# Layer-0 output projection: weight load split into pieces with a semaphore each, and contraction order rearranged to match

A Trainium2 kernel in raw Bass, reviewed for correctness before it was run.

## The reference

~~~python
import math
import jax, jax.numpy as jnp
from jax import lax
import numpy as np
D_MODEL = 1024
BATCH = 1
SEQ = 1024
DEPTH = 2
DEC_BATCH = 8
DEC_SEQ = 16
PAST_LEN = 1024
CHUNK = 64
N_EVEN = (DEPTH + 1) // 2
N_ODD = DEPTH // 2
EPS = 1e-6
CONV_W = 4
NEG_INF = -1e30
LRU_WIDTH = D_MODEL // 2
LRU_HEADS = 8
LRU_BLOCK = LRU_WIDTH // LRU_HEADS
LRU_C = 8.0
HEAD_DIM = 64
ATT_HEADS = (D_MODEL // 2) // HEAD_DIM
ATT_KV_HEADS = 2
ATT_GROUP = ATT_HEADS // ATT_KV_HEADS
WINDOW = 128
ROT_DIM = HEAD_DIM // 4
ROPE_THETA = 500000.0
ATT_WIDTH = ATT_HEADS * HEAD_DIM
KV_WIDTH = ATT_KV_HEADS * HEAD_DIM
EVEN_IN = 2 * LRU_WIDTH + ATT_WIDTH + 2 * KV_WIDTH + ATT_WIDTH
EVEN_MIX = LRU_WIDTH + ATT_WIDTH
EVEN_SPLITS = (LRU_WIDTH, 2 * LRU_WIDTH, 2 * LRU_WIDTH + ATT_WIDTH,
               2 * LRU_WIDTH + ATT_WIDTH + KV_WIDTH, 2 * LRU_WIDTH + ATT_WIDTH + 2 * KV_WIDTH)
GDN_DK = 128
GDN_DV = 128
GDN_HEADS = D_MODEL // GDN_DV
GDN_KW = GDN_HEADS * GDN_DK
GDN_VW = GDN_HEADS * GDN_DV
GDN_CONV_CH = 2 * GDN_KW + GDN_VW
ODD_IN = GDN_CONV_CH + GDN_VW + 2 * GDN_HEADS
ODD_SPLITS = (GDN_CONV_CH, GDN_CONV_CH + GDN_VW, GDN_CONV_CH + GDN_VW + GDN_HEADS)
kernel_name = "hybrid_streaming_encoder_step"
def rms_norm(x, g):
    xf = x.astype(jnp.float32)
    y = xf * lax.rsqrt(jnp.mean(xf * xf, axis=-1, keepdims=True) + EPS)
    return (y * g.astype(jnp.float32)).astype(x.dtype)
def l2_normalize(x):
    return x * lax.rsqrt(jnp.sum(x * x, axis=-1, keepdims=True) + EPS)
def modulate(c, mod_w, mod_b):
    mod = jnp.dot(jax.nn.silu(c), mod_w) + mod_b
    shift, scale, gate = jnp.split(mod, 3, axis=-1)
    return shift[:, None], scale[:, None], gate[:, None]
def causal_dwconv(u, buf, w):
    t = u.shape[1]
    ext = jnp.concatenate([buf.astype(u.dtype), u], axis=1)
    y = ext[:, 0:t] * w[0]
    for j in range(1, CONV_W):
        y = y + ext[:, j:j + t] * w[j]
    return y, ext[:, t:]
def partial_rope(x, pos):
    half = ROT_DIM // 2
    inv = ROPE_THETA ** (-(jnp.arange(half, dtype=jnp.float32) * 2.0 / ROT_DIM))
    ang = pos.astype(jnp.float32)[:, None] * inv[None, :]
    cos = jnp.cos(ang)[None, :, None, :]
    sin = jnp.sin(ang)[None, :, None, :]
    xf = x.astype(jnp.float32)
    x1 = xf[..., :half]
    x2 = xf[..., half:ROT_DIM]
    out = jnp.concatenate([x1 * cos - x2 * sin, x2 * cos + x1 * sin, xf[..., ROT_DIM:]], axis=-1)
    return out.astype(x.dtype)
def rg_lru(x, h0, w_a, b_a, w_x, b_x, lam):
    bsz, t, _ = x.shape
    xf = x.astype(jnp.float32)
    xb = xf.reshape(bsz, t, LRU_HEADS, LRU_BLOCK)
    r = jax.nn.sigmoid(jnp.einsum('bthi,hij->bthj', xb, w_a.astype(jnp.float32)).reshape(bsz, t, LRU_WIDTH) + b_a)
    i = jax.nn.sigmoid(jnp.einsum('bthi,hij->bthj', xb, w_x.astype(jnp.float32)).reshape(bsz, t, LRU_WIDTH) + b_x)
    log_a = -LRU_C * r * jax.nn.softplus(-lam.astype(jnp.float32))
    a = jnp.exp(log_a)
    gated_x = jnp.sqrt(-jnp.expm1(2.0 * log_a)) * (i * xf)
    def combine(lhs, rhs):
        a_l, b_l = lhs
        a_r, b_r = rhs
        return a_l * a_r, a_r * b_l + b_r
    a_cum, h_zero = lax.associative_scan(combine, (a, gated_x), axis=1)
    h = h_zero + a_cum * h0.astype(jnp.float32)[:, None]
    return h.astype(x.dtype), h[:, -1].astype(x.dtype)
def sink_window_attention(q, k, v, k_past, v_past, n_past_valid, sinks):
    bsz, t = q.shape[:2]
    cb = min(CHUNK, t)
    nb = t // cb
    m = WINDOW + cb
    k_ext = jnp.concatenate([k_past.astype(k.dtype), k], axis=1)
    v_ext = jnp.concatenate([v_past.astype(v.dtype), v], axis=1)
    idx = jnp.arange(nb)[:, None] * cb + jnp.arange(m)[None, :]
    kb = jnp.take(k_ext, idx, axis=1)
    vb = jnp.take(v_ext, idx, axis=1)
    qb = q.reshape(bsz, nb, cb, ATT_KV_HEADS, ATT_GROUP, HEAD_DIM)
    s = jnp.einsum('bnqhgd,bnmhd->bnhgqm', qb, kb,
                   preferred_element_type=jnp.float32) * (HEAD_DIM ** -0.5)
    valid = idx >= (WINDOW - n_past_valid)
    s = jnp.where(valid[None, :, None, None, None, :], s, NEG_INF)
    sink = sinks.astype(jnp.float32).reshape(ATT_KV_HEADS, ATT_GROUP)[None, None, :, :, None, None]
    mx = jnp.maximum(jnp.max(s, axis=-1, keepdims=True), sink)
    p = jnp.exp(s - mx)
    p = p / (jnp.sum(p, axis=-1, keepdims=True) + jnp.exp(sink - mx))
    o = jnp.einsum('bnhgqm,bnmhd->bnqhgd', p.astype(v.dtype), vb)
    return o.reshape(bsz, t, ATT_WIDTH)
def unit_lower_inverse(a, n):
    t = jnp.broadcast_to(jnp.eye(n, dtype=a.dtype), a.shape)
    p = -a
    n_steps = (n - 1).bit_length()
    for step in range(n_steps):
        t = t + jnp.matmul(t, p)
        if step + 1 < n_steps:
            p = jnp.matmul(p, p)
    return t
def gated_delta_rule(q, k, v, g, beta, s0):
    bsz, t, h, _ = q.shape
    dv = v.shape[-1]
    cb = min(CHUNK, t)
    nc = t // cb
    def chunks(a):
        a = a.reshape(bsz, nc, cb, h, -1)
        return jnp.transpose(a, (1, 0, 3, 2, 4))
    qc, kc, vc = chunks(q), chunks(k), chunks(v)
    gc = chunks(g[..., None])[..., 0]
    bc = chunks(beta[..., None])[..., 0]
    gcum = jnp.cumsum(gc, axis=-1)
    strict = jnp.tril(jnp.ones((cb, cb), dtype=bool), -1)
    incl = jnp.tril(jnp.ones((cb, cb), dtype=bool))
    diff = gcum[..., :, None] - gcum[..., None, :]
    decay_strict = jnp.where(strict, jnp.exp(jnp.where(strict, diff, 0.0)), 0.0)
    decay_incl = jnp.where(incl, jnp.exp(jnp.where(incl, diff, 0.0)), 0.0)
    k_beta = kc * bc[..., None]
    a_mat = jnp.einsum('nbhid,nbhjd->nbhij', k_beta, kc) * decay_strict
    t_mat = unit_lower_inverse(a_mat, cb)
    w = jnp.matmul(t_mat, k_beta * jnp.exp(gcum)[..., None])
    u = jnp.matmul(t_mat, vc * bc[..., None])
    qk = jnp.einsum('nbhid,nbhjd->nbhij', qc, kc) * decay_incl
    def step(state, inp):
        q_i, k_i, w_i, u_i, qk_i, g_i = inp
        v_new = u_i - jnp.einsum('bhck,bhkv->bhcv', w_i, state)
        o_i = (jnp.einsum('bhck,bhkv->bhcv', q_i * jnp.exp(g_i)[..., None], state)
               + jnp.einsum('bhcj,bhjv->bhcv', qk_i, v_new))
        g_last = g_i[..., -1:]
        k_dec = k_i * jnp.exp(g_last - g_i)[..., None]
        state = state * jnp.exp(g_last)[..., None] + jnp.einsum('bhck,bhcv->bhkv', k_dec, v_new)
        return state, o_i
    s_final, o = lax.scan(step, s0, (qc, kc, w, u, qk, gcum))
    o = jnp.transpose(o, (1, 0, 3, 2, 4)).reshape(bsz, t, h, dv)
    return o, s_final
def even_layer(x, c, conv_buf, h0, k_past, v_past, n_past_valid, pos0,
               mod_w, mod_b, norm_pre, norm_post, w_in, conv_w, conv_b,
               w_a, b_a, w_x, b_x, lam, sinks, w_out):
    bsz, t, _ = x.shape
    shift, scale, gate = modulate(c, mod_w, mod_b)
    hmod = rms_norm(x, norm_pre) * (1.0 + scale) + shift
    u = jnp.dot(hmod, w_in)
    x_a, g_a, q, k, v, g_b = jnp.split(u, EVEN_SPLITS, axis=-1)
    xc, new_buf = causal_dwconv(x_a, conv_buf, conv_w)
    h, h_last = rg_lru(xc + conv_b, h0, w_a, b_a, w_x, b_x, lam)
    y_a = h * jax.nn.silu(g_a)
    pos = pos0 + jnp.arange(t, dtype=jnp.int32)
    q = partial_rope(q.reshape(bsz, t, ATT_HEADS, HEAD_DIM), pos)
    k = partial_rope(k.reshape(bsz, t, ATT_KV_HEADS, HEAD_DIM), pos)
    v = v.reshape(bsz, t, ATT_KV_HEADS, HEAD_DIM)
    y_b = sink_window_attention(q, k, v, k_past, v_past, n_past_valid, sinks) * jax.nn.silu(g_b)
    y = jnp.dot(jnp.concatenate([y_a, y_b], axis=-1), w_out)
    x = x + gate * rms_norm(y, norm_post)
    return x, new_buf, h_last, k, v
def odd_layer(x, c, conv_buf, s0, mod_w, mod_b, norm_pre, norm_post, w_in,
              conv_w, a_log, dt_bias, head_norm, w_out):
    bsz, t, _ = x.shape
    shift, scale, gate = modulate(c, mod_w, mod_b)
    hmod = rms_norm(x, norm_pre) * (1.0 + scale) + shift
    u = jnp.dot(hmod, w_in)
    qkv, z, b, a = jnp.split(u, ODD_SPLITS, axis=-1)
    qkv_c, new_buf = causal_dwconv(qkv, conv_buf, conv_w)
    qkv_c = jax.nn.silu(qkv_c).astype(jnp.float32)
    q, k, v = jnp.split(qkv_c, (GDN_KW, 2 * GDN_KW), axis=-1)
    q = l2_normalize(q.reshape(bsz, t, GDN_HEADS, GDN_DK)) * (GDN_DK ** -0.5)
    k = l2_normalize(k.reshape(bsz, t, GDN_HEADS, GDN_DK))
    v = v.reshape(bsz, t, GDN_HEADS, GDN_DV)
    beta = jax.nn.sigmoid(b.astype(jnp.float32))
    g = -jnp.exp(a_log.astype(jnp.float32)) * jax.nn.softplus(a.astype(jnp.float32) + dt_bias)
    o, s_new = gated_delta_rule(q, k, v, g, beta, s0.astype(jnp.float32))
    o = rms_norm(o, head_norm) * jax.nn.silu(z.reshape(bsz, t, GDN_HEADS, GDN_DV).astype(jnp.float32))
    y = jnp.dot(o.reshape(bsz, t, GDN_VW).astype(x.dtype), w_out)
    x = x + gate * rms_norm(y, norm_post)
    return x, new_buf, s_new.astype(x.dtype)
def setup_inputs(seed: int = 0) -> dict:
    key = jax.random.key(seed)
    ks = iter(jax.random.split(key, 48))
    f32 = jnp.float32
    def nrm(shape, scale):
        return jax.random.normal(next(ks), shape, f32) * scale
    x_prompt = nrm((BATCH, SEQ, D_MODEL), 1.0)
    x_sample = nrm((DEC_BATCH, DEC_SEQ, D_MODEL), 1.0)
    state_lru_conv = nrm((N_EVEN, DEC_BATCH, CONV_W - 1, LRU_WIDTH), 1.0)
    state_lru_h = nrm((N_EVEN, DEC_BATCH, LRU_WIDTH), 0.5)
    cache_swa_k = nrm((N_EVEN, DEC_BATCH, WINDOW, ATT_KV_HEADS, HEAD_DIM), 1.0)
    cache_swa_v = nrm((N_EVEN, DEC_BATCH, WINDOW, ATT_KV_HEADS, HEAD_DIM), 1.0)
    state_gdn_conv = nrm((N_ODD, DEC_BATCH, CONV_W - 1, GDN_CONV_CH), 1.0)
    state_gdn_s = nrm((N_ODD, DEC_BATCH, GDN_HEADS, GDN_DK, GDN_DV), GDN_DK ** -0.5)
    c_prompt = nrm((BATCH, D_MODEL), 1.0)
    c_sample = nrm((DEC_BATCH, D_MODEL), 1.0)
    ev_mod_w = nrm((N_EVEN, D_MODEL, 3 * D_MODEL), 0.2 * D_MODEL ** -0.5)
    ev_mod_b = nrm((N_EVEN, 3 * D_MODEL), 0.02)
    ev_norm_pre = 1.0 + nrm((N_EVEN, D_MODEL), 0.02)
    ev_norm_post = 1.0 + nrm((N_EVEN, D_MODEL), 0.02)
    ev_w_in = nrm((N_EVEN, D_MODEL, EVEN_IN), D_MODEL ** -0.5)
    lru_conv_w = nrm((N_EVEN, CONV_W, LRU_WIDTH), CONV_W ** -0.5)
    lru_conv_b = nrm((N_EVEN, LRU_WIDTH), 0.02)
    lru_w_a = nrm((N_EVEN, LRU_HEADS, LRU_BLOCK, LRU_BLOCK), LRU_BLOCK ** -0.5)
    lru_b_a = nrm((N_EVEN, LRU_WIDTH), 0.02)
    lru_w_x = nrm((N_EVEN, LRU_HEADS, LRU_BLOCK, LRU_BLOCK), LRU_BLOCK ** -0.5)
    lru_b_x = nrm((N_EVEN, LRU_WIDTH), 0.02)
    u_lam = jax.random.uniform(next(ks), (N_EVEN, LRU_WIDTH), f32, 0.9, 0.999)
    lru_lambda = jnp.log(u_lam) - jnp.log1p(-u_lam)
    swa_sinks = nrm((N_EVEN, ATT_HEADS), 1.0)
    ev_w_out = nrm((N_EVEN, EVEN_MIX, D_MODEL), EVEN_MIX ** -0.5)
    od_mod_w = nrm((N_ODD, D_MODEL, 3 * D_MODEL), 0.2 * D_MODEL ** -0.5)
    od_mod_b = nrm((N_ODD, 3 * D_MODEL), 0.02)
    od_norm_pre = 1.0 + nrm((N_ODD, D_MODEL), 0.02)
    od_norm_post = 1.0 + nrm((N_ODD, D_MODEL), 0.02)
    od_w_in = nrm((N_ODD, D_MODEL, ODD_IN), D_MODEL ** -0.5)
    gdn_conv_w = nrm((N_ODD, CONV_W, GDN_CONV_CH), CONV_W ** -0.5)
    gdn_a_log = jnp.log(jax.random.uniform(next(ks), (N_ODD, GDN_HEADS), f32, 1.0, 16.0))
    dt = jnp.exp(jax.random.uniform(next(ks), (N_ODD, GDN_HEADS), f32, math.log(1e-3), math.log(1e-1)))
    gdn_dt_bias = dt + jnp.log(-jnp.expm1(-dt))
    gdn_head_norm = 1.0 + nrm((N_ODD, GDN_DV), 0.02)
    od_w_out = nrm((N_ODD, GDN_VW, D_MODEL), GDN_VW ** -0.5)
    return {
        'x_prompt': x_prompt, 'x_sample': x_sample,
        'state_lru_conv': state_lru_conv, 'state_lru_h': state_lru_h,
        'cache_swa_k': cache_swa_k, 'cache_swa_v': cache_swa_v,
        'state_gdn_conv': state_gdn_conv, 'state_gdn_s': state_gdn_s,
        'c_prompt': c_prompt, 'c_sample': c_sample,
        'ev_mod_w': ev_mod_w, 'ev_mod_b': ev_mod_b, 'ev_norm_pre': ev_norm_pre, 'ev_norm_post': ev_norm_post,
        'ev_w_in': ev_w_in, 'lru_conv_w': lru_conv_w, 'lru_conv_b': lru_conv_b,
        'lru_w_a': lru_w_a, 'lru_b_a': lru_b_a, 'lru_w_x': lru_w_x, 'lru_b_x': lru_b_x,
        'lru_lambda': lru_lambda, 'swa_sinks': swa_sinks, 'ev_w_out': ev_w_out,
        'od_mod_w': od_mod_w, 'od_mod_b': od_mod_b, 'od_norm_pre': od_norm_pre, 'od_norm_post': od_norm_post,
        'od_w_in': od_w_in, 'gdn_conv_w': gdn_conv_w, 'gdn_a_log': gdn_a_log, 'gdn_dt_bias': gdn_dt_bias,
        'gdn_head_norm': gdn_head_norm, 'od_w_out': od_w_out,
    }
def reference(x_prompt, x_sample, state_lru_conv, state_lru_h, cache_swa_k, cache_swa_v,
              state_gdn_conv, state_gdn_s, c_prompt, c_sample,
              ev_mod_w, ev_mod_b, ev_norm_pre, ev_norm_post, ev_w_in, lru_conv_w, lru_conv_b,
              lru_w_a, lru_b_a, lru_w_x, lru_b_x, lru_lambda, swa_sinks, ev_w_out,
              od_mod_w, od_mod_b, od_norm_pre, od_norm_post, od_w_in, gdn_conv_w, gdn_a_log,
              gdn_dt_bias, gdn_head_norm, od_w_out):
    xp, xs = x_prompt, x_sample
    bp = xp.shape[0]
    lru_conv_p, lru_conv_s, lru_h_p, lru_h_s = [], [], [], []
    swa_k_p, swa_k_s, swa_v_p, swa_v_s = [], [], [], []
    gdn_conv_p, gdn_conv_s, gdn_s_p, gdn_s_s = [], [], [], []
    for layer in range(DEPTH):
        if layer % 2 == 0:
            e = layer // 2
            ew = (ev_mod_w[e], ev_mod_b[e], ev_norm_pre[e], ev_norm_post[e], ev_w_in[e],
                  lru_conv_w[e], lru_conv_b[e], lru_w_a[e], lru_b_a[e], lru_w_x[e], lru_b_x[e],
                  lru_lambda[e], swa_sinks[e], ev_w_out[e])
            zero_buf = jnp.zeros((bp, CONV_W - 1, LRU_WIDTH), xp.dtype)
            zero_h = jnp.zeros((bp, LRU_WIDTH), xp.dtype)
            zero_kv = jnp.zeros((bp, WINDOW, ATT_KV_HEADS, HEAD_DIM), xp.dtype)
            xp, buf_p, h_p, k_p, v_p = even_layer(xp, c_prompt, zero_buf, zero_h, zero_kv, zero_kv, 0, 0, *ew)
            xs, buf_s, h_s, k_s, v_s = even_layer(xs, c_sample, state_lru_conv[e], state_lru_h[e],
                                                  cache_swa_k[e], cache_swa_v[e], WINDOW, PAST_LEN, *ew)
            lru_conv_p.append(buf_p)
            lru_conv_s.append(buf_s)
            lru_h_p.append(h_p)
            lru_h_s.append(h_s)
            swa_k_p.append(k_p[:, -WINDOW:])
            swa_v_p.append(v_p[:, -WINDOW:])
            swa_k_s.append(k_s)
            swa_v_s.append(v_s)
        else:
            o = layer // 2
            ow = (od_mod_w[o], od_mod_b[o], od_norm_pre[o], od_norm_post[o], od_w_in[o],
                  gdn_conv_w[o], gdn_a_log[o], gdn_dt_bias[o], gdn_head_norm[o], od_w_out[o])
            zero_buf = jnp.zeros((bp, CONV_W - 1, GDN_CONV_CH), xp.dtype)
            zero_s = jnp.zeros((bp, GDN_HEADS, GDN_DK, GDN_DV), jnp.float32)
            xp, buf_p, st_p = odd_layer(xp, c_prompt, zero_buf, zero_s, *ow)
            xs, buf_s, st_s = odd_layer(xs, c_sample, state_gdn_conv[o], state_gdn_s[o], *ow)
            gdn_conv_p.append(buf_p)
            gdn_conv_s.append(buf_s)
            gdn_s_p.append(st_p)
            gdn_s_s.append(st_s)
    return (xp, xs,
            jnp.stack(lru_conv_p), jnp.stack(lru_conv_s),
            jnp.stack(lru_h_p), jnp.stack(lru_h_s),
            jnp.stack(swa_k_p), jnp.stack(swa_k_s),
            jnp.stack(swa_v_p), jnp.stack(swa_v_s),
            jnp.stack(gdn_conv_p), jnp.stack(gdn_conv_s),
            jnp.stack(gdn_s_p), jnp.stack(gdn_s_s))
_drawn_inputs = setup_inputs
def setup_inputs(seed=0):
    import zlib
    import numpy as np
    out = dict(_drawn_inputs(seed))
    spreads = {}
    factors = {'ev_norm_pre': 2.755,
     'ev_norm_post': 8.0,
     'lru_b_a': 8.0,
     'lru_b_x': 7.57,
     'swa_sinks': 8.0,
     'od_norm_post': 8.0,
     'gdn_head_norm': 8.0}
    for name, (base, spread) in spreads.items():
        noise = np.random.default_rng([zlib.crc32(name.encode()), seed]).standard_normal(out[name].shape)
        drawn = base * np.exp(spread * noise) if base else spread * noise
        out[name] = __import__('jax').numpy.asarray(drawn.astype(out[name].dtype))
    for name, factor in factors.items():
        out[name] = (out[name] * factor).astype(out[name].dtype)
    return out
~~~

## The kernel before

This version passed the check below.

Parts that the change does not touch are left out, as marked.

~~~python
from contextlib import ExitStack
import numpy as np
import concourse.bass as bass
from concourse import mybir
F32 = mybir.dt.float32
ALU = mybir.AluOpType
ACT = mybir.ActivationFunctionType
AX = mybir.AxisListType
P = 128
D = 1024
KT = D // P
SEQ, NS, DS = 1024, 8, 16
NT = SEQ // P + 1
TOK = NT * P
NC = TOK // 3
LW = 512
LM = LW // P
H = 8
HD = 64
TAPS = 4
PRE = TAPS - 1
UW = PRE + SEQ + NS * (PRE + DS)
UC = UW - PRE
US = PRE + SEQ
EPS = 1e-6
LN4 = float(np.log(4.0))
NEG = -1e30
WIN = 128
def wait(eng, sem, value):
    eng.wait_ge(sem, value)
    if not isinstance(value, int):
        eng.sem_inc(PASSED[eng.engine], 1)
PASSED = {}
TURN_BANK = (6, 7, 5, 6)
BA_GROUPS = 6
BA_PARTS = ((2, 0, 0, NC), (2, 64, NC, 2 * NC), (3, 0, 2 * NC, 5 * NC // 2), (3, 64, 5 * NC // 2, TOK))
TURNED = {(4, 1): 0, (5, 0): 1, (5, 1): 2, (6, 0): 3, (6, 1): 4, (7, 0): 5, (7, 1): 6, (8, 1): 7}
NORMED = {3: (0, 1), 4: (2, 3), 5: (4, 5), 6: (6,), 7: (7,), 8: (8,)}
HELD = 4
GROUPS, GB = 12, 9
ORDER = (1, 0, 2, 3)
UPPER = 8
SAMPLE_DVE = {"kqs": 1, "r": 2, "vn": 3, "vm": 4, "o": 5, "state": 6}
SAMPLE_MM = {"kqs": 1, "turn": 2, "tr": 3, "o": 4, "kv": 5}
ACT_STEP = {"c_th": 1, "sp_ln": 2, "ba_ln": 3, "rows_ready": 4, "ca_exp": 5}
DVE_STEP = {"mod_zero0": 1, "sc_ready": 2, "l_const": 3, "mod_zero1": 4, "columns1": 5, "gl_ready": 6,
            "ca_arg": 7, "ca_ready": 8}
X_PIECES = ((0, 1), (1, 3), (3, 6), (6, 9))
SLOTS = ([3, 3, 2, 3, 2, 3, 2, 3] + [3, 3] + [3, 3]
         + [2, 2] + [2, 2, 2] * 2 + [2, 2, 3] * 3 + [2, 2, 2] + [2, 2, 4]
         + [4, 4, 4])
TAIL = len(SLOTS) - 4
def _spans():
    assert sum(SLOTS) == GROUPS * 8
    ends = [sum(SLOTS[:p + 1]) for p in range(len(SLOTS))]
    return list(zip([0] + ends, ends))
SPANS = _spans()
def products(p):
    for i in range(*SPANS[p]):
        if i < UPPER:
            yield 0, GROUPS * 8 - UPPER + i
        else:
            yield 1, i - UPPER
def ended(p):
    return [(dh, j // 8) for dh, j in products(p) if j % 8 == 7] if p >= 0 else []
EARLY = (0, 1, 2, 3, 8)
LATE = (4, 5, 6, 7)
FIRST = 3
def shares(p):
    if p >= FIRST:
        for i in range(2 * (p - FIRST), 2 * (p - FIRST) + 2):
            yield divmod(i, KT - 1)
assert 2 * (len(SLOTS) - FIRST) == 2 * len(EARLY) * (KT - 1)
SLOT_OF = {g: p for p in range(len(SLOTS)) for dh, g in ended(p) if dh}
TANH = {SLOT_OF[2] + TAPS + 1: 0, SLOT_OF[5] + TAPS + 1: 1, len(SLOTS) - 1: 2}
assert SLOT_OF[8] + TAPS <= len(SLOTS) - 1
class Count:
    def __init__(self, eng, sem):
        self.eng, self.sem, self.n = eng, sem, 0
        self.last = sem, 0
    def mark(self, ins):
        self.n += 1
        self.last = self.sem, self.n
        return ins.then_inc(self.sem, 1)
    def tell(self, ins, sem, value):
        self.last = sem, value
        return ins.then_inc(sem, 1)
    def sync(self):
        wait(self.eng, *self.last)
def tiles(n, body):
    for i in range(n):
        body(i)
def nine(body):
    for t in range(NT):
        body(t, t % 2, t // 2)
def past(t, n):
    return not isinstance(t, int) or t >= n
def bc(ap, axis, n):
    a = ap.unsqueeze(axis)
    shape = list(a.shape)
    shape[axis] = n
    return a.broadcast_to(shape)
def encoder(nc, I, O):
    ctx = ExitStack()
    with ctx:
        sem_made = {}
        def sem(name):
            if name not in sem_made:
                sem_made[name] = ctx.enter_context(nc.semaphore(name))
            return sem_made[name]
        ARENA = 53200
        mem = ctx.enter_context(nc.sbuf_tensor("mem", [P, ARENA], F32))
        psum = ctx.enter_context(nc.psum_tensor("psum", [P, 8, 512], F32))
        at = [0]
        def take(*shape):
            n = int(np.prod(shape))
            ap = mem[:, at[0]:at[0] + n]
            at[0] += n
            assert at[0] <= ARENA, at[0]
            if len(shape) > 1:
                names = "abcd"[:len(shape)]
                ap = ap.rearrange(f"p ({' '.join(names)}) -> p {' '.join(names)}",
                                  **{k: s for k, s in zip(names[1:], shape[1:])})
            return ap
        HT = take(KT, TOK)
        YT = take(KT, TOK)
        ident = take(P)
        gate = take(2, D)
        modT = take(16, 9)
        npre = take(2, KT)
        scT = take(KT, 32)
        stat = take(16)
        halfneg = take(8)
        fixed_end = at[0]
        X = take(NT, D)
        x_end = at[0]
        def tok(ap, t):
            return ap[:, :, bass.ds(t * P, P)]
        wout_at = at[0]
        wout = take(KT, D)
        at[0] += 2 * D
        xh = take(2, D)
# ... lines 143 to 153 left out
        UA = take(LM, UW)
# ... lines 155 to 179 left out
        SS = take(8, 2 * WIN)
        PT = take(2, 4, P)
# ... lines 182 to 186 left out
        CV = take(3, UW)
# ... lines 188 to 192 left out
        RR, VN, QE, SP = take(P), take(P), take(P), take(P)
# ... lines 194 to 201 left out
        EE = take(NT, P)
        UM = take(NT - 1, P)
        kd_at = at[0]
        KD, VB, EQ, YF = take(NT, P), take(NT, P), take(NT, P), take(NT, P)
        XW = take(NT - 1, 64)
        SS1 = take(NS, P)
        VM = take(2, P)
        KQS = take(2, P)
# ... lines 210 to 214 left out
        CA = take(4, NT, H)
        EG = take(H, 16)
        MU = take(2, P)
        CW = take(3 * H, TAPS)
# ... lines 219 to 222 left out
        OO = VB
        at[0] = s1_at
        Z, Z1 = take(2, TOK), take(2, TOK)
        assert at[0] <= wout_at + KT * D
        at[0] = wout_at + KT * D
        wba = take(KT, 40)
        reset = take(TOK)
        nega, dtb, GL = take(1), take(1), take(16)
        assert at[0] <= wout_at + KT * D + 2 * D
        Z2, GR = take(2, TOK), take(3, TOK)
        assert at[0] <= hc_at
        w1out = [w.rearrange("p k c -> p (k c)") for w in wr]
        otmp1 = w1out.pop()
        w1out += [t[:, i, 0:D] for i in range(3) for t in (CV, U1)][:5]
        oj1 = U1[:, 2, 0:D]
        at[0] = ee_at
        XT = take(2, D)
        assert at[0] <= kd_at
        PART = HT.rearrange("p k t -> p (k t)").rearrange("p (t d) -> p t d", d=D)
        x1_dram = nc.dram_tensor("x1_dram", (P, NT, D), F32, kind="Internal").ap()
        row_dram = nc.dram_tensor("row_dram", (H, TOK), F32, kind="Internal").ap()
        eg_dram = nc.dram_tensor("eg_dram", (H, 16), F32, kind="Internal").ap()
        block = ctx.enter_context(nc.Block())
        B = lambda b: psum[:, b, :]
        @block.sync
        def _(sp):
            PASSED[sp.engine] = sem("sp_passed")
            for ap, name in ((ident, "ident"), (cT, "cT"), (npre, "npre")):
                sp.dma_start(ap, I[name]).then_inc(sem("const_in"), 16)
            def mod_rows(l):
                sp.wait_ge(sem("dve_step"), DVE_STEP[f"mod_zero{l}"])
                sp.dma_start(modb[0:9], I["modb"][l:l + 1, :].broadcast_to([9, 3 * D])
                             ).then_inc(sem("modb_in"), 16)
                for g in range(4):
                    sp.dma_start(fold[32 * g:32 * g + 9], I["ident"][0:9, 0:9]
                                 ).then_inc(sem("modb_in"), 16)
                for g in range(4):
                    sp.dma_start(sel[32 * g:32 * g + 9], I["sel"]).then_inc(sem("modb_in"), 16)
                sp.dma_start(npost, I["npost"][l:l + 1, :].broadcast_to([P, D])
                             ).then_inc(sem("modb_in"), 16)
            def mod_loads(l, n):
                if n >= 2:
                    sp.wait_ge(sem("mod_mm"), 6 * l + n - 1)
                sp.dma_start(mw[l][:, n % 2], I["modw"][l, n]).then_inc(sem(f"mw_in{n % 2}"), 16)
            for q, (a, b) in enumerate(X_PIECES):
                sp.dma_start(X[:, a:b], I["x"][:, a:b]).then_inc(sem(f"x_in{q}"), 16)
            for n in range(2):
                mod_loads(0, n)
            mod_rows(0)
            for n in range(2, 4):
                mod_loads(0, n)
            for c in range(2):
                sp.dma_start(w0[:, c], I["w0"][c]).then_inc(sem(f"w0_in{c}"), 16)
            for n in range(4, 6):
                mod_loads(0, n)
            sp.dma_start(wqkv, I["wqkv"]).then_inc(sem("wqkv_in"), 16)
            for c in (2, 3):
                sp.wait_ge(sem("xa_mm"), 3 * (c - 1))
                sp.dma_start(w0[:, c % 2], I["w0"][c]).then_inc(sem(f"w0_in{c % 2}"), 16)
            sp.wait_ge(sem("xa_mm"), 9)
            sp.dma_start(w0[:, 0], I["w0"][4]).then_inc(sem("w0_in0"), 16)
            sp.wait_ge(sem("mod_done"), 1)
            sp.wait_ge(sem("n_tp"), NT)
            for ap, name in ((cw0, "cw0"), (gbias, "gbias"), (lam, "lam"), (h0, "h0")):
                sp.dma_start(ap, I[name]).then_inc(sem("lru_in"), 16)
            for m in range(LM):
                sp.dma_start(UA[:, m, US:].rearrange("p (s u) -> p s u", s=NS)[:, :, 0:PRE],
                             I["cs0"][:, m]).then_inc(sem("lru_in"), 16)
            for m in range(LM):
                if m:
                    sp.wait_ge(sem("l_mm"), 6 * m)
                sp.dma_start(gw, I["gw"][m]).then_inc(sem("gw_in"), 16)
                for q in range(2):
                    if m == 0 and q == 0:
                        continue
                    if m == 0:
                        sp.wait_ge(sem("xa_mm"), 12)
                    else:
                        sp.wait_ge(sem("g_mm"), 6 * m + 3 * q - 3)
                    sp.dma_start(w0[:, q], I["w0"][m * 2 + 4 + q]).then_inc(sem(f"w0_in{q}"), 16)
            sp.wait_ge(sem("xc_ready"), LM)
            sp.wait_ge(sem("hist0"), 2 * LM)
            sp.dma_start(amask, I["amask"]).then_inc(sem("att_in"), 16)
            sp.dma_start(rope, I["rope"]).then_inc(sem("att_in"), 16)
            sp.dma_start(kc, I["kc"]).then_inc(sem("att_in"), 16)
            sp.dma_start(vc, I["vc"]).then_inc(sem("att_in"), 16)
            sp.dma_start(sinkP, I["sinkP"].broadcast_to([P, 8])).then_inc(sem("att_in"), 16)
            sp.dma_start(sinkS, I["sinkS"]).then_inc(sem("att_in"), 16)
            sp.dma_start(O["cb0"], cb0).then_inc(sem("out0"), 16)
            sp.wait_ge(sem("l_y"), LM)
            sp.dma_start(O["hc"], hc).then_inc(sem("out0"), 16)
            sp.dma_start(smask.rearrange("p s k -> p (s k)"),
                         I["smask"].broadcast_to([P, NS * 2 * WIN])).then_inc(sem("att_in"), 16)
            wo_d = 6
            sp.wait_ge(sem("g_mm"), 6 * LM)
            sp.dma_start(wout[:, wo_d:], I["wout"][0, :, wo_d:]).then_inc(sem("wout_in"), 16)
            for q, t in enumerate((7, 8)):
                sp.wait_ge(sem("rope_done"), t + 1)
                sp.dma_start(O["kout"][q], QK[:, 8:10]).then_inc(sem("kout"), 16)
            for q, t in enumerate((7, 8)):
                sp.dma_start(O["vout"][q], V[:, t + 1]).then_inc(sem("out0"), 16)
            sp.wait_ge(sem("qkv_mm"), NT)
            sp.dma_start(wout[:, 0:wo_d], I["wout"][0, :, 0:wo_d]).then_inc(sem("wout_in"), 16)
            sp.wait_ge(sem("wout_in"), 32)
            mod_loads(1, 0)
            mod_loads(1, 1)
            sp.wait_ge(sem("o_ev"), NT)
            sp.wait_ge(sem("out0"), 64)
            sp.wait_ge(sem("kout"), 32)
            mod_rows(1)
            for ap, name in ((wba, "wba"), (reset[0:H], "reset"), (nega[0:H], "alog"), (dtb[0:H], "dtb")):
                sp.dma_start(ap, I[name]).then_inc(sem("ba_in"), 16)
            for n in range(2, 6):
                mod_loads(1, n)
            def weights(h, m):
                sp.dma_start(wr[m], I["w1"][h * 4 + m]).then_inc(sem(f"w1_in{m}"), 16)
            def keep(t):
                sp.wait_ge(sem("x1_done"), t + 1)
                sp.dma_start(x1_dram[:, t], X[:, t]).then_inc(sem("x1_out0" if t < HELD else "x1_out1"), 16)
            for t in range(3):
                keep(t)
            sp.wait_ge(sem("mod_ev"), 12)
            for m in ORDER[:2]:
                weights(0, m)
            for t in range(3, NT - 1):
                keep(t)
            sp.wait_ge(sem("out_mm"), NT)
            for m in ORDER[2:]:
                weights(0, m)
            keep(NT - 1)
            sp.wait_ge(sem("mod_done"), 2)
            sp.wait_ge(sem("n_tp"), 2 * NT)
            sp.wait_ge(sem("x1_out0"), 16 * HELD)
            sp.wait_ge(sem("x1_out1"), 16 * (NT - HELD))
            for ap, src in ((MU, I["maskU"][:, :, 1]), (M8, I["mask8"]), (CW, I["cw1"]), (HN, I["hn"])):
                sp.dma_start(ap, src).then_inc(sem("l1_in"), 16)
            for q in range(4):
                r = slice(32 * q, 32 * q + 32)
                sp.dma_start(LMc[r], I["lmask"][0:32, 0:5, 0:32]).then_inc(sem("l1_in"), 16)
                sp.dma_start(IDc[r], I["ident"][0:32, 0:32]).then_inc(sem("l1_in"), 16)
            def history(h):
                for i in range(3):
                    sp.dma_start(U1[:, i, US:].rearrange("p (s u) -> p s u", s=NS)[:, :, 0:PRE],
                                 I["cs1"][:, bass.ds(h * 3 + ORDER[i], 1)]
                                 .rearrange("p a s u -> p (a s) u")).then_inc(sem("cs_in"), 16)
            history(0)
            sp.wait_ge(sem("act_step"), ACT_STEP["rows_ready"])
            sp.dma_start(row_dram, GR[0:H, 1]).then_inc(sem("rows_out"), 16)
            sp.dma_start(eg_dram, GL[0:H]).then_inc(sem("rows_out"), 16)
            sp.wait_ge(sem("rows_out"), 32)
            sp.wait_ge(sem("col_tr"), 1)
            sp.dma_start(EG.rearrange("p h g -> p (h g)"),
                         eg_dram.rearrange("(a h) g -> a (h g)", a=1).broadcast_to([P, H * 16])
                         ).then_inc(sem("l1_in"), 16)
            def rows(h):
                sp.dma_start(EE.rearrange("p c t -> p (c t)"),
                             row_dram[bass.ds(h, 1)].broadcast_to([P, TOK])
                             ).then_inc(sem("rowb_in"), 16)
            rows(0)
            for i in range(3):
                sp.wait_ge(sem("pj_mm"), 3 * i + 3)
                weights(1, ORDER[i])
            def head(h, ahead):
                if not (isinstance(h, int) and h == 0):
                    sp.wait_ge(sem("ss_out"), 16 * h)
                sp.dma_start(SS1, I["gs"][bass.ds(h, 1)].rearrange("a p s v -> p (a s) v")
                             ).then_inc(sem("ss_in"), 16)
                if not ahead:
                    sp.wait_ge(sem("pj_mm"), 12 * H - 3)
                    for k in range(KT):
                        if k in (3, 5, 7):
                            sp.wait_ge(sem("s1_ready"), 3 * H + (k - 7) // 2)
                        sp.dma_start(w1out[k], I["wout"][1, :, k]
                                     ).then_inc(sem("wout1_in" if k < KT - 1 else "wout_in"), 16)
                    sp.wait_ge(sem("hist1"), 6 * H)
                    sp.dma_start(O["cb1"], CB1).then_inc(sem("out1"), 16)
                if ahead:
                    sp.wait_ge(sem("s1_ready"), 3 * h + 3)
                    history(h + 1)
                    sp.wait_ge(sem("pj_mm"), 12 * h + 12)
                    weights(h + 1, 3)
                    sp.wait_ge(sem("eq_ready"), 3 * h + 3)
                    rows(h + 1)
                for i in range(3):
                    if ahead > 1:
                        sp.wait_ge(sem("pj_mm"), 12 * h + 3 * i + 15)
                        weights(h + 2, ORDER[i])
                    if i == 1:
                        sp.wait_ge(sem("sample_dve"), 6 * h + SAMPLE_DVE["state"])
                        sp.dma_start(O["ss"][bass.ds(h, 1)].rearrange("a p s v -> p (a s) v"), SS1
                                     ).then_inc(sem("ss_out"), 16)
                sp.wait_ge(sem("st_ready"), 8 * h + 8)
                sp.dma_start(O["sp"][bass.ds(h, 1)].rearrange("a p v -> p (a v)"), SP
                             ).then_inc(sem("sp_out"), 16)
            for h in range(H - 2):
                head(h, 2)
            head(H - 2, 1)
            def residual(i):
                if i >= 2:
                    sp.wait_ge(sem(f"y_out{i % 2}"), 16 * (i // 2))
                sp.dma_start(XT[:, i % 2], x1_dram[:, (EARLY + LATE)[i]]).then_inc(sem(f"xt_in{i % 2}"), 16)
            head(H - 1, 0)
            sp.wait_ge(sem("eq_ready"), 3 * H)
            sp.wait_ge(sem("w_ev"), 6 * H)
            residual(0)
            for i, t in enumerate(EARLY + LATE):
# ... lines 429 to 438 left out
        def _(pool):
# ... lines 440 to 443 left out
            def norm(l, t, slot):
                T = l * NT + t
# ... lines 446 to 568 left out
        def _(pe):
            PASSED[pe.engine] = sem("pe_passed")
            def mm(*a, **k):
                return pe.matmul(*a, **k)
            def tr(out, in_, n=P):
                return pe.transpose(out, in_, ident[0:n, 0:n])
            def mod_chunk(l, n, slot, turn, bank):
                pe.wait_ge(sem(f"mw_in{slot}"), 16 * (3 * l + 1) + 16 * turn)
                if l and n >= 2:
                    pe.wait_ge(sem("mod_ev"), 6 * l - 1 + n)
                for k in range(KT):
                    r = slice(32 * (k % 4), 32 * (k % 4) + 32)
                    i = mm(B(bank)[r], scT[:, k], mw[l][:, slot, k], start=(k < 4), stop=(k >= 4))
                i.then_inc(sem("mod_mm"), 1)
            def mod_turn():
                for j in range(16):
                    i = tr(B(4 + j // 4)[:, (j % 4) * P:(j % 4 + 1) * P], modrow[:, j * P:(j + 1) * P])
                i.then_inc(sem("mod_tr"), 1)
            def gate_turn(w, bank):
                for n in range(2):
                    i = mm(B(bank + n), sel[:, w], modrow[:, 2 * D + n * 512:2 * D + (n + 1) * 512],
                           start=True, stop=True)
                i.then_inc(sem("gate_mm"), 1)
            def norm(l, t, slot):
                pe.wait_ge(sem("n_xh"), l * NT + t + 1)
                if past(t, 2):
                    pe.wait_ge(sem("n_ev"), l * NT + t - 1)
                elif l:
                    pe.wait_ge(sem("dve_step"), DVE_STEP["columns1"])
                for k in range(KT):
                    i = tr(B(4 + 2 * slot + k // 4)[:, (k % 4) * P:(k % 4 + 1) * P],
                           xh[:, slot, k * P:(k + 1) * P])
                i.then_inc(sem("n_tp"), 1)
            pe.wait_ge(sem("const_in"), 48)
            for t in range(NT):
                norm(0, t, t % 2)
            pe.wait_ge(sem("dve_step"), DVE_STEP["sc_ready"])
            for n in range(4):
                mod_chunk(0, n, n % 2, n // 2, n)
            pe.wait_ge(sem("modb_in"), 16 * 10)
            pe.wait_ge(sem("mod_ev"), 4)
            pe.wait_ge(sem("n_ev"), NT)
            mod_turn()
            pe.wait_ge(sem("n_ev"), NT)
            def project(c, slot, sname, wait):
                for n in range(3):
                    wait(n)
                    for k in range(KT):
                        if sname == "xa_mm" and c == 0 and n == 0:
                            pe.wait_ge(sem("h_mod"), k + 1)
                        i = mm(B(slot * 3 + n)[:, 0:NC], w0[:, slot, k], HT[:, k, n * NC:(n + 1) * NC],
                               start=(k == 0), stop=(k == KT - 1))
                    i.then_inc(sem(sname), 1)
            def xa_turn(c, n):
                if c == 0:
                    pe.wait_ge(sem("h_mod"), KT if n < 2 else KT + 1)
                elif c >= 2:
                    pe.wait_ge(sem("xa_ev"), 3 * c + n - 5)
            for c in range(4):
                pe.wait_ge(sem(f"w0_in{c % 2}"), 16 * (c // 2 + 1))
                project(c, c % 2, "xa_mm", lambda n: xa_turn(c, n) if c or n else None)
                if c == 0:
                    mod_chunk(0, 4, 0, 2, 6)
                    mod_chunk(0, 5, 1, 2, 7)
                if c == 1:
                    pe.wait_ge(sem("mod_ev"), 6)
                    gate_turn(0, 6)
                if c == 2:
                    pe.wait_ge(sem("gate_ev"), 1)
                    gate_turn(1, 6)
            def gates(m):
                pe.wait_ge(sem("gw_in"), 16 * m + 16)
                pe.wait_ge(sem("xc_ready"), m + 1)
                if m == 0:
                    pe.wait_ge(sem("mod_done"), 1)
                for i in range(6):
                    if m or i >= 2:
                        pe.wait_ge(sem("lz_ev"), 6 * m + i - 1)
                    mm(B(6 + i % 2)[:, 0:NC], gw[:, i // 3], xc[:, (i % 3) * NC:(i % 3 + 1) * NC],
                       start=True, stop=True).then_inc(sem("l_mm"), 1)
                for q in range(2):
                    pe.wait_ge(sem(f"w0_in{q}"), 16 * m + 48)
                    project(m, q, "g_mm",
                            lambda n: pe.wait_ge(sem("xa_ev"), 6 + 3 * q + n + 1) if m == 0
                            else pe.wait_ge(sem("g_ev"), 6 * m + 3 * q + n - 5))
            tiles(LM, gates)
            pe.wait_ge(sem("wqkv_in"), 16)
            hcol = lambda k, t: HT[:, k, t * P:(t + 1) * P]
            def kv(t, lo, hi):
                if lo == 0:
                    if t:
                        pe.wait_ge(sem("qkv_ev"), t)
                    else:
                        pe.wait_ge(sem("g_ev"), 6 * LM - 4)
                for k in range(lo, hi):
                    mm(B(1)[:, 0:256], hcol(k, t), wqkv[:, k, 512:], start=(k == 0), stop=(k == KT - 1))
            def queries(t):
                for k in range(KT):
                    i = mm(B(0), hcol(k, t), wqkv[:, k, 0:512], start=(k == 0), stop=(k == KT - 1))
                i.then_inc(sem("qkv_mm"), 1)
            def out(t, slot):
                if past(t, 2):
                    pe.wait_ge(sem("out_ev"), t - 1)
                for n in range(2):
                    for k in range(KT):
                        i = mm(B(2 * slot + n), YT[:, k, t * P:(t + 1) * P], wout[:, k, n * 512:(n + 1) * 512],
                               start=(k == 0), stop=(k == KT - 1))
                    if n == 1:
                        i.then_inc(sem("out_mm"), 1)
                    if (t, n) == (4, 0):
                        pe.wait_ge(sem("mod_ev"), 12)
                        mod_turn()
                    if (t, n) in TURNED:
                        u = TURNED[t, n]
                        norm(1, u, u % 2)
            def att(t):
                first = isinstance(t, int) and t == 0
                sample = isinstance(t, int) and t == NT - 1
                pe.wait_ge(sem("rope_done"), t + 1)
                if first:
                    pe.wait_ge(sem("g_ev"), 6 * LM)
                    pe.wait_ge(sem("kv_zero"), 2)
                else:
                    pe.wait_ge(sem("qT_ev"), t)
                    pe.wait_ge(sem("s_add"), 2 * t)
                for j in range(4):
                    tr(B(2)[:, j * P:(j + 1) * P], QK[:, 2 * j:2 * j + 2].rearrange("p v d -> p (v d)"))
                tr(B(4)[:, 0:P], QK[:, 8:10].rearrange("p v d -> p (v d)")).then_inc(sem("qk_tp"), 1)
                if not sample:
                    kv(t + 1, 0, 3)
                pe.wait_ge(sem("qT_ev"), t + 1)
                if first:
                    pe.wait_ge(sem("lz_ev"), 6 * LM)
                for q in range(2):
                    for j in (2 * q, 2 * q + 1):
                        for v in range(2):
                            vs = slice(v * HD, (v + 1) * HD)
                            if not sample:
                                i = mm(B(4 + 2 * q + v)[:, (j % 2) * 256:(j % 2 + 1) * 256], qT[vs, j],
                                       kT[vs, t * P:(t + 2) * P], start=True, stop=True)
                                continue
                            for a in range(2):
                                w = qT.rearrange("p j t -> p (j t)")[vs, (2 * j + a) * 64:(2 * j + a + 1) * 64]
                                mm(B(4 + j)[vs, a * 256:a * 256 + P], w, kc[vs, 2 * j + a],
                                   start=True, stop=True)
                                i = mm(B(4 + j)[vs, a * 256 + P:a * 256 + 256], w,
                                       kT[vs, NT * P:(NT + 1) * P], start=True, stop=True)
                    i.then_inc(sem("s_mm"), 1)
                if not sample:
                    kv(t + 1, 3, KT)
                    queries(t + 1)
                else:
                    pe.wait_ge(sem("wout_in"), 32)
                    pe.wait_ge(sem("l_y"), LM)
                    out(0, 0)
                def turn(u):
                    pe.wait_ge(sem("p_norm"), 4 * t + u + 1)
                    if u == 3:
                        pe.wait_ge(sem("pt_ev"), 4 * t + 1)
                    elif not first:
                        pe.wait_ge(sem("pt_ev"), 4 * t)
                    for a in range(2):
                        n = 2 * u + a if sample else 4 * a + u
                        for w in range(2):
                            i = tr(B(TURN_BANK[u])[:, (2 * a + w) * P:(2 * a + w + 1) * P],
                                   SS[:, n, w * P:(w + 1) * P])
                    i.then_inc(sem("pt_tp"), 1)
                def weigh(u):
                    pe.wait_ge(sem("pt_ev"), 4 * t + u + 1)
                    if u == 0 and not first:
                        pe.wait_ge(sem("o_ev"), t)
                    for a in range(2):
                        for v in range(2):
                            vs = slice(v * HD, (v + 1) * HD)
                            if sample:
                                s = 2 * u + a
                                o = B(3)[vs, s * HD:(s + 1) * HD]
                                mm(o, vc[:, s, vs], PT[:, u % 2, 2 * a, vs], start=True, stop=False)
                                i = mm(o, V[:, NT, vs], PT[:, u % 2, 2 * a + 1, vs],
                                       start=False, stop=True)
                            else:
                                i = mm(B(3)[vs, u * P:(u + 1) * P], V[:, t + a, vs], PT[:, u % 2, 2 * v + a],
                                       start=(a == 0), stop=(a == 1))
                    i.then_inc(sem("pv_mm"), 1)
                turn(0)
                turn(1)
                turn(2)
                weigh(0)
                turn(3)
                for u in range(1, 4):
                    weigh(u)
            kv(0, 0, KT)
            queries(0)
            tiles(NT, att)
            pe.wait_ge(sem("o_ev"), NT)
            for t in range(1, NT):
                out(t, t % 2)
                if t <= 3:
                    for n in (2 * t - 2, 2 * t - 1):
                        mod_chunk(1, n, n % 2, n // 2, 4 + n % 2)
            def ba(pair):
                for k in range(KT):
                    for bank, r, a, b in pair:
                        i = mm(B(bank)[r:r + 40, 0:b - a], wba[:, k], HT[:, k, a:b],
                               start=(k == 0), stop=(k == KT - 1))
                i.then_inc(sem("ba_mm"), 1)
            def product(h, j):
                g, k = divmod(j, KT)
                i, n = divmod(g, 3)
                m = ORDER[i]
                if k == 0:
                    if n == 0:
                        pe.wait_ge(sem(f"w1_in{m}"), 16 * h + 16)
                    if g < 2:
                        if not (isinstance(h, int) and h == 0):
                            pe.wait_ge(sem("z_ev"), 3 * h + g - 1)
                    elif g < 11:
                        pe.wait_ge(sem("pj_ev"), 9 * h + g - 1)
                    else:
                        pe.wait_ge(sem("z_ev"), 3 * h + 1)
                x = mm(B(g % 2)[:, 0:NC], wr[m][:, k], HT[:, k, n * NC:(n + 1) * NC],
                       start=(k == 0), stop=(k == KT - 1))
                if k == KT - 1:
                    x.then_inc(sem("pj_mm"), 1)
            col = lambda m, k: S1[:, m, k * P:(k + 1) * P]
            at_ = lambda bk, i: B(bk)[:, i * P:(i + 1) * P]
            strips = [slice(32 * q, 32 * q + 32) for q in range(4)]
            def fill(h, p, ahead):
                for dh, j in products(p):
                    if ahead or not dh:
                        product(h + dh, j)
                if not ahead:
                    for u, k in shares(p):
                        share(u, k)
            def share(u, k):
                t, n = EARLY[u // 2], u % 2
                if k == 0:
                    if u == 0:
                        pe.wait_ge(sem("y1_done"), 3 * H - 3)
                        pe.wait_ge(sem("z_ev"), 3 * H)
                        pe.wait_ge(sem("wout1_in"), 16 * (KT - 1))
                    elif u >= 2:
                        pe.wait_ge(sem("part_ev"), u - 1)
                x = mm(B(n), YT[:, k, t * P:(t + 1) * P], w1out[k][:, n * 512:(n + 1) * 512],
                       start=(k == 0), stop=(k == KT - 2))
                if k == KT - 2:
                    x.then_inc(sem("part_mm"), 1)
            def out1(i, t, ks):
                if i == 0:
                    pe.wait_ge(sem("part_ev"), 2 * len(EARLY))
                    pe.wait_ge(sem("wout_in"), 48)
                elif i == 1:
                    pe.wait_ge(sem("sample_dve"), 6 * H)
                else:
                    pe.wait_ge(sem("out_ev"), NT + i - 1)
# ... lines 824 to 860 left out
            def rest(h, ahead):
                first = isinstance(h, int) and h == 0
                lo, hi = range(4), range(4, 8)
                L = 6 * h
# ... lines 865 to 1059 left out
        def _(act):
# ... lines 1061 to 1261 left out
            def rest(h, ahead):
                L = 6 * h
# ... lines 1264 to 1363 left out
        def _(dve):
# ... lines 1365 to 1664 left out
            def silu(h, m):
                dve.wait_ge(sem("th1"), 3 * h + m + 1)
                T = U1[:, m, PRE:]
# ... lines 1668 to 1747 left out
            def rest(h, ahead):
                L = 6 * h
# ... lines 1750 to 1917 left out
def _shape_constants():
# ... lines 1919 to 1934 left out
    pos = np.concatenate([np.arange(SEQ), np.tile(1024 + np.arange(DS), NS)]).astype(np.float32)
# ... lines 1936 to 1957 left out
def _lay_out(a):
# ... lines 1959 to 1977 left out
    wo = np.concatenate([wo[:512], wo[512:][pair]])
    d["wout"] = np.stack([_rows(wo), _rows(a["od_w_out"][0])])
    d["cw0"] = np.ascontiguousarray(np.stack(
        [_cols(a["lru_conv_w"][0, j]) for j in range(TAPS)] + [_cols(a["lru_conv_b"][0])], 2))
# ... lines 1982 to 2011 left out
_OUTS = {"y": (P, NT, D), "cb0": (P, LM, 1 + NS, PRE), "hc": (P, LM, 1 + NS), "kout": (2, P, 2, HD),
# ... lines 2013 to 2027 left out
def kernel(**inputs):
# ... lines 2029 to 2032 left out
    ins = {k: nc.dram_tensor(k, v.shape, F32, kind="ExternalInput").ap() for k, v in arrays.items()}
    outs = {k: nc.dram_tensor(k, shape, F32, kind="ExternalOutput").ap() for k, shape in _OUTS.items()}
# ... lines 2035 to 2038 left out
~~~

## The change

The first output-projection tile should start as soon as part of `wout` is in SBUF, without waiting for all eight row blocks. Blocks 6 and 7 are already loaded early, so the contraction begins with them. Blocks 0 to 5 arrive as three DMAs of two blocks, each with its own semaphore, and the TensorEngine waits for each pair just before its first use. Later tiles need no further wait, because the engine runs in order.

~~~diff
--- before.py
+++ after.py
@@ -36,8 +36,9 @@
 BA_PARTS = ((2, 0, 0, NC), (2, 64, NC, 2 * NC), (3, 0, 2 * NC, 5 * NC // 2), (3, 64, 5 * NC // 2, TOK))
 TURNED = {(4, 1): 0, (5, 0): 1, (5, 1): 2, (6, 0): 3, (6, 1): 4, (7, 0): 5, (7, 1): 6, (8, 1): 7}
 NORMED = {3: (0, 1), 4: (2, 3), 5: (4, 5), 6: (6,), 7: (7,), 8: (8,)}
 HELD = 4
+WOUT_ORDER = (6, 7, 0, 1, 2, 3, 4, 5)
 GROUPS, GB = 12, 9
 ORDER = (1, 0, 2, 3)
 UPPER = 8
 SAMPLE_DVE = {"kqs": 1, "r": 2, "vn": 3, "vm": 4, "o": 5, "state": 6}
@@ -321,10 +322,12 @@
                 sp.dma_start(O["kout"][q], QK[:, 8:10]).then_inc(sem("kout"), 16)
             for q, t in enumerate((7, 8)):
                 sp.dma_start(O["vout"][q], V[:, t + 1]).then_inc(sem("out0"), 16)
             sp.wait_ge(sem("qkv_mm"), NT)
-            sp.dma_start(wout[:, 0:wo_d], I["wout"][0, :, 0:wo_d]).then_inc(sem("wout_in"), 16)
-            sp.wait_ge(sem("wout_in"), 32)
+            for q in range(3):
+                sp.dma_start(wout[:, 2 * q:2 * q + 2], I["wout"][0, :, 2 * q:2 * q + 2]
+                             ).then_inc(sem(f"wout_in{q}"), 16)
+            sp.wait_ge(sem("wout_in2"), 16)
             mod_loads(1, 0)
             mod_loads(1, 1)
             sp.wait_ge(sem("o_ev"), NT)
             sp.wait_ge(sem("out0"), 64)
@@ -669,11 +672,13 @@
             def out(t, slot):
                 if past(t, 2):
                     pe.wait_ge(sem("out_ev"), t - 1)
                 for n in range(2):
-                    for k in range(KT):
+                    for k in WOUT_ORDER:
+                        if t == 0 and n == 0 and k in (0, 2, 4):
+                            pe.wait_ge(sem(f"wout_in{k // 2}"), 16)
                         i = mm(B(2 * slot + n), YT[:, k, t * P:(t + 1) * P], wout[:, k, n * 512:(n + 1) * 512],
-                               start=(k == 0), stop=(k == KT - 1))
+                               start=(k == WOUT_ORDER[0]), stop=(k == WOUT_ORDER[-1]))
                     if n == 1:
                         i.then_inc(sem("out_mm"), 1)
                     if (t, n) == (4, 0):
                         pe.wait_ge(sem("mod_ev"), 12)
@@ -717,9 +722,9 @@
                 if not sample:
                     kv(t + 1, 3, KT)
                     queries(t + 1)
                 else:
-                    pe.wait_ge(sem("wout_in"), 32)
+                    pe.wait_ge(sem("wout_in"), 16)
                     pe.wait_ge(sem("l_y"), LM)
                     out(0, 0)
                 def turn(u):
                     pe.wait_ge(sem("p_norm"), 4 * t + u + 1)
~~~

## The check

The check is the build for the chip, then a run in the instruction-level simulator with its race detector on. The run must end, and the outputs must be finite and agree with the reference within bounds. The ways it can end:

A. it passes
B. a data race: two accesses to the same memory (SBUF, PSUM or DRAM) that nothing orders, a PSUM bank conflict among them
C. a semaphore race: a wait that different increments can meet, or an increment or clear that is not ordered with a wait and can change what the wait sees
D. deadlock or hang: instructions wait on each other for ever, whether the build finds the cycle, the simulator stops, or the run times out
E. NaN or inf turns up in an output or on the way
F. wrong values: finite, but they differ from the reference by more than the check allows
G. a read of memory that was never written or still holds another tile's data, or an access out of bounds
H. the build refuses the kernel: no space, an operand or instruction that the hardware rules do not allow, or a check of the builder such as low-precision accumulation
I. the chip stops the program with an error

## The review, before the run

**New waits in layer 0.** `wo_d` is 6, so the early DMA fills `wout[:, 6:]` and raises `wout_in` to 16. The sample branch of `att` now waits `pe.wait_ge(sem("wout_in"), 16)`, which covers k = 6 and 7, the first two entries of `WOUT_ORDER`.

The three new DMAs fill blocks 0–1, 2–3 and 4–5. They raise `wout_in0`, `wout_in1` and `wout_in2` to 16 each. The waits at k = 0, 2, 4 use `k // 2` = 0, 1, 2, so each pair is guarded before its first read. All of this happens at t = 0, n = 0. The n = 1 pass and tiles 1 to 8 follow on the same in-order engine. Safe.

**Accumulation flags.** `start=(k == WOUT_ORDER[0])` is k = 6 and `stop=(k == WOUT_ORDER[-1])` is k = 5. These are the first and last matmuls issued, so exactly one matmul opens each group in banks `2 * slot + n`. Only the fp32 summation order changes. Safe.

**Operand readiness.** `YT` blocks 0–3 are covered by `l_y`. The attention blocks of tile 0 are covered by the earlier `o_ev` waits in `weigh(0)`. Starting at k = 6 therefore reads nothing too early.

**Overwriting the old contents.** All three DMAs still follow `sp.wait_ge(sem("qkv_mm"), NT)`. Destination slices are disjoint and match their sources. Safe.

**Later reuse of the `wout` region.** SP now waits only `wout_in2` before `mod_loads(1, 0)`, so it no longer observes the other pieces itself. The PE observes all four pieces before `out_mm` rises, and reuse goes through PE progress. SP's old wait ordered the start of the next loads and is not what protects `wout`. Acceptable.

**One semaphore per DMA in flight.** The three new pieces do not share a count, so a partial completion cannot satisfy the wrong wait. This fits the Trainium skill's DMA page, which asks for one semaphore per in-flight slot.

**Total count of `wout_in`.** This semaphore also serves layer 1, and it deserves the least trust. In `head(H - 1, 0)`, SP loads the eight `w1out` blocks with `sem("wout1_in" if k < KT - 1 else "wout_in")`. Seven go to `wout1_in`, and the last adds 16 to `wout_in`. The PE consumes it in `out1`:

`pe.wait_ge(sem("wout_in"), 48)`

- Before: 16 (blocks 6–7) + 16 (blocks 0–5) + 16 (`w1out[7]`) = 48. The wait is met exactly.
- After: 16 (blocks 6–7) + 16 (`w1out[7]`) = 32. The middle 16 moved to `wout_in0..2`.

The diff has no hunk at `out1`, so the threshold stays 48. `head` is called with `ahead == 0` only once, so the final block adds its 16 once. No other visible line increments `wout_in`. The omitted SP lines follow the residual loads, and the earlier version needed nothing from them to reach 48.

At `i == 0` the PE therefore stops in `out1`, after `part_ev` is satisfied. It never issues the last layer-1 projection matmuls, and the engines that evacuate them and store the output wait behind it. The threshold should have become 32.

**Anything earlier.** The 16-wait on `wout_in` can be met only by the first DMA. The `w1out[7]` increment comes after `pj_mm` reaches `12 * H - 3`, well past that wait, so there is no semaphore race. Three extra semaphores are unlikely to exhaust the 256 on the core, of which some are reserved. No shape or dtype changed.

Chances: A 2%, B 1%, C 1%, D 94%, E 0.5%, F 0.5%, G 0.5%, H 0.5%, I 0%.

Forecast: D.

## The result

The version deadlocked.

~~~text
DeadlockException: Deadlock detected!
simulate(): machine quiescent with 17 timeline(s) still parked — deadlock:
  core 0 I-1022: parked on SemWait { wait: SyncWait { sync_type: semaphore, id: 173, ant_name: Some("o_ss"), wait_mode: sem_ge_imm, wait_value: Some(10), wait_reg: None }, receive_overhead_ns: 35 }
  core 0 I-1024: parked on DeviceAcquire { device: Engine { engine: Pool, component: WAIT_STAGE }, role: OTHER, parts: DeviceParts { mask: 65535, mode: 0 } }
  core 0 I-1026: parked on DeviceAcquire { device: Engine { engine: Pool, component: WAIT_STAGE }, role: OTHER, parts: DeviceParts { mask: 65535, mode: 0 } }
  core 0 I-1028: parked on DeviceAcquire { device: Engine { engine: Pool, component: WAIT_STAGE }, role: OTHER, parts: DeviceParts { mask: 65535, mode: 0 } }
  core 0 I-1030: parked on DeviceAcquire { device: Engine { engine: Pool, component: WAIT_STAGE }, role: OTHER, parts: DeviceParts { mask: 65535, mode: 0 } }
  core 0 I-1032: parked on DeviceAcquire { device: Engine { engine: Pool, component: WAIT_STAGE }, role: OTHER, parts: DeviceParts { mask: 65535, mode: 0 } }
  core 0 I-1034: parked on DeviceAcquire { device: Engine { engine: Pool, component: WAIT_STAGE }, role: OTHER, parts: DeviceParts { mask: 65535, mode: 0 } }
  core 0 I-1036: parked on DeviceAcquire { device: Engine { engine: Pool, component: WAIT_STAGE }, role: OTHER, parts: DeviceParts { mask: 65535, mode: 0 } }
  core 0 I-1038: parked on DeviceAcquire { device: Engine { engine: Pool, component: WAIT_STAGE }, role: OTHER, parts: DeviceParts { mask: 65535, mode: 0 } }
  core 0 I-1046: parked on DeviceAcquire { device: Engine { engine: Pool, component: ISSUE_QUEUE }, role: OTHER, parts: DeviceParts { mask: 65535, mode: 0 } }
  core 0 I-11314: parked on SemWait { wait: SyncWait { sync_type: semaphore, id: 206, ant_name: Some("out_ev"), wait_mode: sem_ge_imm, wait_value: Some(10), wait_reg: None }, receive_overhead_ns: 4 }
  core 0 I-14301: parked on SemWait { wait: SyncWait { sync_type: semaphore, id: 141, ant_name: Some("out_mm"), wait_mode: sem_ge_imm, wait_value: Some(10), wait_reg: None }, receive_overhead_ns: 11 }
  core 0 I-387: parked on SemWait { wait: SyncWait { sync_type: semaphore, id: 135, ant_name: Some("x1_done"), wait_mode: sem_ge_imm, wait_value: Some(10), wait_reg: None }, receive_overhead_ns: 0 }
  core 0 I-9593: parked on SemWait { wait: SyncWait { sync_type: semaphore, id: 126, ant_name: Some("wout_in"), wait_mode: sem_ge_imm, wait_value: Some(48), wait_reg: None }, receive_overhead_
~~~

## The repair

A later version passed the same check. Against the failing version:

~~~diff
--- before.py
+++ after.py
@@ -815,19 +815,19 @@
                     elif u >= 2:
                         pe.wait_ge(sem("part_ev"), u - 1)
                 x = mm(B(n), YT[:, k, t * P:(t + 1) * P], w1out[k][:, n * 512:(n + 1) * 512],
                        start=(k == 0), stop=(k == KT - 2))
                 if k == KT - 2:
                     x.then_inc(sem("part_mm"), 1)
             def out1(i, t, ks):
                 if i == 0:
                     pe.wait_ge(sem("part_ev"), 2 * len(EARLY))
-                    pe.wait_ge(sem("wout_in"), 48)
+                    pe.wait_ge(sem("wout_in"), 32)
                 elif i == 1:
                     pe.wait_ge(sem("sample_dve"), 6 * H)
                 else:
                     pe.wait_ge(sem("out_ev"), NT + i - 1)
                 for n in range(2):
                     for k in ks:
                         if k == KT - 1:
                             pe.wait_ge(sem("y1_done"), 3 * H - 1 if t in EARLY else 3 * H)
                         x = mm(B(4 * (i % 2) + n), YT[:, k, t * P:(t + 1) * P],
~~~

## Why

**The fault.** A semaphore that several DMAs share lost one of its contributions, and a later wait on its running total was left unchanged.

In the version before, `wout_in` received three increments of 16:
- the early load of `wout[:, wo_d:]`, with `wo_d = 6`;
- the load of `wout[:, 0:wo_d]`;
- in `head(H - 1, 0)`, the last `w1out` block, by `sem("wout1_in" if k < KT - 1 else "wout_in")` at k = 7.

The sum is 48. It met `pe.wait_ge(sem("wout_in"), 48)` in `out1` exactly.

The change replaced the second load by three DMAs that raise `sem(f"wout_in{q}")`, which are separate semaphores. Only 16 + 16 = 32 remains for `wout_in`. The change lowered the layer-0 wait in `att` from 32 to 16, but it left the 48 in `out1`.

**Code order.**
- On the SP side, both increments of `wout_in` come before the `residual` loads. The first is in layer 0, and the second is the `w1out` loop of `head(H - 1, 0)`.
- On the PE side, the wait for 48 stands in `out1` at `i == 0`, after the wait on `part_ev` and before the first matmul of that call.

The PE is the waiter. No engine holds anything back from it, because no increment that could lift the count above 32 exists in the printed code. This is a missing increment. No ring of engines waiting on each other is needed.

**The message.** I-9593 is parked on `wout_in` with `wait_value: Some(48)`, and the only printed wait on `wout_in` with that threshold is the one in `out1`. The other parked waits follow from it:
- Layer 0 raises `out_mm` once for each of NT = 9 tiles, so the wait for `out_mm` at 10 needs the first layer-1 tile. The blocked PE never produces it.
- The waits for `out_ev` at 10 and `x1_done` at 10 also lie one past the nine tiles of layer 0. This fits consumers further down the same chain.
- The Pool instructions parked on `WAIT_STAGE` and `ISSUE_QUEUE` fit a queue behind the wait on `o_ss` at 10.

**The repair.** One line changes: `pe.wait_ge(sem("wout_in"), 32)`. The remaining two DMAs sum to 32. The PE already passed `wout_in` at 16 in `att`, so reaching 32 means the whole of the `w1out[7]` load has arrived.

This is a cure. The wait still guards the last block before `out1` can read it, and blocks 0 to 6 keep `wout1_in`. Layer-0 blocks 0 to 5 have their own waits in `out`, so `out1` needs nothing from them.

The repair leaves the three-piece load, `WOUT_ORDER` and the start and stop flags untouched. The repaired version passed, so none of these needed altering to pass the check.

**What is not settled.** The tool text does not name the engine for the waits on `out_ev`, `out_mm` and `x1_done`, and the lines that issue them are left out, apart from the PE's own `out_ev` wait in `out1`, which equals 10 at `i == 2` and comes after the wait the PE is parked on. It is cut off at I-9593, so three of the 17 parked timelines are not printed. It also does not give the value of `wout_in` at the stop. The 32 is counted from the code.

## On a chip

Yes: on a chip the TensorEngine would also wait for ever, since nothing raises the semaphore to 48. The Trainium skill's page on debugging hangs names an unsatisfiable set of semaphore waits as a cause of kernel-level hangs, and says that an execute which outlives the timeout ends as `NRT_TIMEOUT` or status 1204. No chip run is shown.

## The review in hindsight

The review was right. The deciding step was to follow `wout_in` past the edited lines into layer 1. There it found the last `w1out` block raising the same semaphore, and the unchanged `pe.wait_ge(sem("wout_in"), 48)` in `out1`.

It then summed both versions, 16 + 16 + 16 = 48 against 16 + 16 = 32, and stated the needed threshold of 32, which is the repair. It also placed the stop at `i == 0`, after the wait on `part_ev`, with the evacuating and storing engines behind it. That agrees with the parked waits for `out_mm` and `out_ev` at 10.

One step rested on inference: some lines were left out, so an extra increment there could not be read directly. The review noted that the earlier version needed nothing from the omitted SP lines to reach 48. That is true of the printed sum, but it does not by itself exclude a surplus increment, because a `wait_ge` for 48 is also met by a larger total. The run supports the count, since the wait stayed parked at 48. No other flaw shows.

## What to carry to other kernels

When a load moves to a new semaphore, search the whole kernel for every increment and every wait on the old one, in later phases as well as next to the edit. A semaphore that counts cumulatively across phases has thresholds that depend on every earlier increment, so recompute each from the new sum. In the failing run the local wait had been lowered correctly, and a wait one layer later still deadlocked the kernel.
